# A change to a kernel

A Trainium2 kernel in Tile. Each change is traced through the code before it is run; then its result is given, and at the end why.

## The inputs

From the reference program:

~~~python
D_MODEL = 1024
BATCH = 1
SEQ = 256
DEPTH = 4
N_MIXERS = 3
BLOCK = 128
N_BUCKETS = 32
MAX_DISTANCE = 128
N_BIAS_CH = 16
DA_HEADS = 8
DA_QK_DIM = 64
DA_V_DIM = 2 * DA_QK_DIM
SB_HEADS = 16
SB_DIM = D_MODEL // SB_HEADS
SW_Q_HEADS = 16
SW_KV_HEADS = 4
SW_DIM = 64
SW_WINDOW = 128
D_FF = 2752
CONV_W = 3
EPS = 1e-6
NEG = -1e30
N_A = (DEPTH + 2) // 3
N_B = (DEPTH + 1) // 3
N_C = DEPTH // 3
DEPTH_2 = 1
PLE_DIM = 256
D_POOL = 512
POOL_WINDOWS = (2, 4, 8, 16)
N_POOL_GROUPS = len(POOL_WINDOWS)
POOL_GROUP = D_POOL // N_POOL_GROUPS
D_ATTN = D_MODEL - D_POOL
N_HEADS = 8
HEAD_DIM = D_ATTN // N_HEADS
MOBA_BLOCK = 256
MOBA_TOPK = 3
Q_CHUNK = 32
NUM_BUCKETS = 32
D_FF_2 = 2816
CONV_WIDTH = 3
D_IN = D_POOL + 3 * D_ATTN
_drawn_inputs = setup_inputs
def setup_inputs(seed=0):
    out = dict(first_inputs(seed))
    for name, value in second_inputs(seed + 1).items():
        if name != "x":
            out[name + "_2"] = value
    return out
def setup_inputs(seed=0):
    import zlib
    import numpy as np
    out = dict(_drawn_inputs(seed))
    spreads = {}
    factors = {'sw_sinks': 4.085, 'conv_b_2': 5.066}
    for name, (base, spread) in spreads.items():
        noise = np.random.default_rng([zlib.crc32(name.encode()), seed]).standard_normal(out[name].shape)
        drawn = base * np.exp(spread * noise) if base else spread * noise
        out[name] = __import__('jax').numpy.asarray(drawn.astype(out[name].dtype))
    for name, factor in factors.items():
        out[name] = (out[name] * factor).astype(out[name].dtype)
    return out
~~~

## The kernel

This version passes the check below.

~~~python
import math
from contextlib import ExitStack
import numpy as np
import concourse.bass as bass
import concourse.tile as tile
from concourse import mybir
F32 = mybir.dt.float32
F32R = mybir.dt.float32r
BF16 = mybir.dt.bfloat16
AF = mybir.ActivationFunctionType
OP = mybir.AluOpType
PSUM = bass.MemoryType.PSUM
DRAM = bass.MemoryType.DRAM
P = 128
S = 256
D = 1024
KT = 8
EPS = 1e-6
BIG = 1e30
DEPTH = 4
F1, F2 = 2752, 2816
NB = 22
HALF = F1 - 21 * P
RAW_BUFS = 3
HL_BUFS = 5
AHEAD = 3
BOOST = 300
PUMP = 8
NBOTH = 3
NS = 4
TAIL = 6
C_ANORM, C_FNORM = 0, 32
C_GMIX, C_GFFN = 64, 72
C_SUBLN = 80
C_PSCALE = 82
C_CONV = 88
C_CONV2 = C_CONV + DEPTH * NB * 8
N_PAR = C_CONV2 + NB * 4
K_ID, K_TRI, K_ONES, K_MASK, K_FIX = 0, 128, 256, 384, 768
N_CONST = 832
def w_stationary(w, cols):
    a = np.concatenate([w[:, c] for c in cols], axis=1)
    n = a.shape[1]
    return a.reshape(KT, P, n).transpose(1, 0, 2).reshape(P, KT * n)
def x_stationary(w, kt0, nkt, c0, c1):
    a = w[kt0 * P:(kt0 + nkt) * P, c0:c1]
    return a.reshape(nkt, P, c1 - c0).transpose(1, 0, 2).reshape(P, nkt * (c1 - c0))
def sl(a, n=P):
    return slice(a, a + n)
def qkv_pairs(out, w, nv, q0, k0, v0, npair):
    def vhalf(h):
        for kt0 in (0, 4):
            out.append(x_stationary(w, kt0, 4, v0 + 512 * h, v0 + 512 * h + 512))
    vhalf(0)
    for b in range(npair):
        if b == 4 and nv == 2:
            vhalf(1)
        out.append(w_stationary(w, [sl(q0 + b * P), sl(k0 + b * P)]))
def ffn_chunks(out, w_up, w_down, f):
    wd = w_down
    if f == F1:
        wd = np.concatenate([w_down, w_down[21 * P:]], axis=0)
    for i in range(NB):
        if f == F1 and i == 21:
            out.append(w_stationary(w_up, [slice(i * P, f), slice(f + i * P, 2 * f)]))
        else:
            out.append(w_stationary(w_up, [sl(i * P), sl(f + i * P)]))
        if 2 <= i < NB - 2 and i % 2 == 0:
            out.append(x_stationary(wd, i - 2, 2, 0, D))
    out.append(x_stationary(wd, NB - 4, 2, 0, D))
    out.append(x_stationary(wd, NB - 2, 2, 0, D))
def pack_weights(a):
    out = []
    for layer in range(DEPTH):
        mixer, slot = layer % 3, layer // 3
        if mixer == 0:
            qkv_pairs(out, a["da_w_qkv"][slot], 2, 0, 1024, 2048, 8)
        elif mixer == 1:
            qkv_pairs(out, a["sb_w_qkv"][slot], 2, 0, 1024, 2048, 8)
        else:
            w = a["sw_w_qkv"][slot]
            out.append(x_stationary(w, 0, KT, 1280, 1536))
            out.append(w_stationary(w, [sl(1024), sl(1152)]))
            for c in range(4):
                out.append(w_stationary(w, [sl(256 * c), sl(256 * c + P)]))
        for kt0 in range(0, KT, 2):
            out.append(x_stationary(a["w_o"][layer], kt0, 2, 0, D))
        ffn_chunks(out, a["ffn_w_up"][layer], a["ffn_w_down"][layer], F1)
    w = a["w_in_2"][0]
    qkv_pairs(out, w, 1, 512, 1024, 1536, 4)
    for c in range(2):
        out.append(w_stationary(w, [sl(256 * c), sl(256 * c + P)]))
    for kt0 in (4, 6, 0, 2):
        out.append(x_stationary(a["w_out_2"][0], kt0, 2, 0, D))
    ffn_chunks(out, a["w_up_2"][0], a["w_down_2"][0], F2)
    out.append(x_stationary(a["w_ple_2"][0], 0, 2, 0, D))
    for kt0 in range(0, KT, 2):
        out.append(x_stationary(a["w_ple_gate_2"][0], kt0, 2, 0, D))
    flat = np.empty((sum(c.shape[1] for c in out) * P,), np.float32)
    at = 0
    for c in out:
        flat[at:at + c.size].reshape(c.shape)[...] = c
        at += c.size
    return flat, [c.shape[1] for c in out]
def pack_params(a):
    par = np.zeros((P, N_PAR), np.float32)
    def cols(at, v):
        par[:, at:at + v.size // P] = v.reshape(-1, P).T
    cols(C_ANORM, a["attn_norm"])
    cols(C_FNORM, a["ffn_norm"])
    cols(C_GMIX, a["g_mix_pre_2"])
    cols(C_GFFN, a["g_ffn_pre_2"])
    cols(C_SUBLN, a["da_subln"])
    cols(C_PSCALE, a["pool_scale_2"])
    for layer in range(DEPTH):
        cw = np.concatenate([a["ffn_conv_w"][layer], a["ffn_conv_b"][layer][None]], axis=0)
        for i in range(NB):
            at = C_CONV + (layer * NB + i) * 8
            if i == 21:
                par[:, at:at + 4] = np.concatenate([cw[:, i * P:F1], cw[:, F1 + i * P:]], axis=1).T
            else:
                par[:, at:at + 4] = cw[:, sl(i * P)].T
                par[:, at + 4:at + 8] = cw[:, sl(F1 + i * P)].T
    cw = np.concatenate([a["conv_w_2"][0], a["conv_b_2"]], axis=0)
    for i in range(NB):
        par[:, C_CONV2 + 4 * i:C_CONV2 + 4 * i + 4] = cw[:, sl(i * P)].T
    return par
def bucket(d):
    if d < 16:
        return max(d, 0)
    return min(16 + int(math.log(d / 16) / math.log(8) * 16), 31)
def constants():
    c = np.zeros((P, N_CONST), np.float32)
    i = np.arange(P)
    c[:, K_ID:K_ID + P] = np.eye(P)
    c[:, K_TRI:K_TRI + P] = i[:, None] >= i[None]
    c[:, K_ONES:K_ONES + P] = 1.0
    diag = np.where(i[:, None] < i[None], 0.0, -BIG)
    c[:, K_MASK:K_MASK + P] = diag
    c[:, K_MASK + 2 * P:K_MASK + 3 * P] = diag
    for g, w in enumerate((2, 4, 8, 16)):
        t = np.arange(16)
        c[:, K_FIX + 16 * g:K_FIX + 16 * g + 16] = w / np.minimum(t + 1, w)
    onehot = np.zeros((33, 768), np.float32)
    for m in range(384):
        dist = 255 - m
        onehot[bucket(dist) if dist >= 0 else 32, m] = 1.0
        onehot[bucket(dist) if 0 <= dist < 128 else 32, 384 + m] = 1.0
    return c, onehot
class Weights:
    def __init__(self, nc, src, cols, raw, hl):
        self.nc, self.src, self.cols, self.raw, self.hl = nc, src, cols, raw, hl
        self.at = [0]
        for c in cols:
            self.at.append(self.at[-1] + c * P)
        self.n = len(cols)
        self.loads, self.halves = 0, 0
        self.rt, self.parts = {}, {}
        self.next = 0
        self.cur = -1
        self.gone = set()
        self.slots = []
        self.apart = {}
    def start(self, k):
        for _ in range(k):
            self._load()
    def _load(self):
        c = self.loads
        n = self.cols[c]
        t = self.raw.tile([P, 2048], F32, name=f"raw{c}", tag="raw")
        src = self.src[self.at[c]:self.at[c + 1]].rearrange("(p n) -> p n", p=P)
        step = n // NS if c == 0 else n
        for o in range(0, n, step):
            self.nc.sync.dma_start(t[:, o:o + step], src[:, o:o + step])
        self.rt[c] = t
        self.loads += 1
    def _free(self, c):
        return c in self.parts or c in self.apart or len(self.slots) < HL_BUFS or self.slots[-HL_BUFS] in self.gone
    def _split(self):
        c, h = divmod(self.halves, NS)
        if h == 0:
            assert self._free(c), c
            if c in self.apart:
                self.parts[c] = self.apart[c]
            else:
                self.slots.append(c)
                self.parts[c] = (self.hl.tile([P, 2048], F32R, name=f"wh{c}", tag="wh"),
                                 self.hl.tile([P, 2048], F32R, name=f"wl{c}", tag="wl"))
        hi, lo = self.parts[c]
        n = self.cols[c] // NS
        s = slice(h * n, h * n + n)
        self.nc.scalar.copy(hi[:, s], self.rt[c][:, s])
        self.nc.vector.tensor_sub(lo[:, s], self.rt[c][:, s], hi[:, s].bitcast(F32))
        self.halves += 1
        if h == NS - 1:
            del self.rt[c]
            if self.loads < self.n:
                self._load()
    def pump(self, k=1):
        for i in range(PUMP):
            c = self.halves // NS
            if c >= self.n or c > self.cur + AHEAD or not self._free(c):
                return
            self._split()
    def take(self):
        c = self.next
        self.next += 1
        self.cur = c
        while self.halves < NS * c + NS:
            self._split()
        return c, self.parts[c]
    def retire(self, c):
        self.gone.add(c)
        del self.parts[c]
def build(ctx, tc, nc, aps, cols, out):
    te, ve, ac, gp = nc.tensor, nc.vector, nc.scalar, nc.gpsimd
    one = ctx.enter_context(tc.tile_pool(name="one", bufs=1))
    raw = ctx.enter_context(tc.tile_pool(name="raw", bufs=RAW_BUFS))
    hl = ctx.enter_context(tc.tile_pool(name="hl", bufs=HL_BUFS))
    tmp = ctx.enter_context(tc.tile_pool(name="tmp", bufs=2))
    ps = ctx.enter_context(tc.tile_pool(name="ps", bufs=4, space=PSUM))
    dr = ctx.enter_context(tc.tile_pool(name="dr", bufs=1, space=DRAM))
    uid = [0]
    def bank(tag):
        uid[0] += 1
        return ps.tile([P, 512], F32, name=f"{tag}{uid[0]}", tag=tag)
    def tt(shape, tag, dt=F32, bufs=None):
        uid[0] += 1
        return tmp.tile(shape, dt, name=f"{tag}_{uid[0]}", tag=tag, bufs=bufs)
    x = one.tile([P, 2, D], F32, name="x")
    cst = one.tile([P, N_CONST], F32, name="cst")
    par = one.tile([P, N_PAR], F32, name="par")
    hTh = one.tile([P, KT, S], F32R, name="hTh")
    hTl = one.tile([P, KT, S], F32R, name="hTl")
    oTh = one.tile([P, KT, S], F32R, name="oTh")
    oTl = one.tile([P, KT, S], F32R, name="oTl")
    v = one.tile([P, 2, D], F32, name="v")
    bias = one.tile([P, 16, S], F32, name="bias")
    small = one.tile([P, 64], F32, name="small")
    nsink = one.tile([P, 32], F32, name="nsink")
    gp.memset(small[:, 60:62], -0.5)
    mhalf = small[:, 60:61]
    ident = cst[:, K_ID:K_ID + P]
    tri = cst[:, K_TRI:K_TRI + P]
    ones = cst[:, K_ONES:K_ONES + P]
    W = Weights(nc, aps["w"], cols, raw, hl)
    onehot = bias[0:33, 0:3, :].rearrange("p a b -> p (a b)")
    tab, ntab = bias[0:33, 3, 0:24], bias[0:33, 3, 32:56]
    lam = bias[:, 4:6, :].rearrange("p a b -> p (a b)").rearrange("p (s j d) -> p s j d", s=2, j=4)
    sk = bias[:, 6, 0:32]
    def svec(i):
        return bias[0:16, 8 + 2 * i:10 + 2 * i, :].rearrange("p a b -> p (a b)")[:, 0:384]
    nc.sync.dma_start(x[:, 0, :], aps["x"][0:P, :])
    nc.sync.dma_start(cst[:, 0:P], aps["const"][:, 0:P])
    nc.sync.dma_start(par[:, 0:C_CONV], aps["par"][:, 0:C_CONV])
    W.start(1)
    nc.sync.dma_start(x[:, 1, :], aps["x"][P:2 * P, :])
    nc.sync.dma_start(onehot, aps["onehot"])
    nc.sync.dma_start(tab[0:32, 0:16], aps["rel_bias"])
    nc.sync.dma_start(tab[0:32, 16:24], aps["rel_bias_2"])
    W.start(1)
    nc.sync.dma_start(lam, aps["da_lambda"].partition_broadcast(P))
    nc.sync.dma_start(sk, aps["sinks"].partition_broadcast(P))
    nc.sync.dma_start(cst[:, P:], aps["const"][:, P:])
    nc.sync.dma_start(par[:, C_CONV:], aps["par"][:, C_CONV:])
    W.start(1)
    lamf = small[:, 40:42]
    subln = small[:, 42:44]
    lsum, lexp = small[:, 44:48], small[:, 48:52]
    vec, skew = {}, {}
    def setup_tables():
        gp.memset(ntab[32:33, :], BIG)
        tc.keep_in_program_order(ve.tensor_scalar(ntab[0:32, :], tab[0:32, :], -1.0, None, op0=OP.mult))
        for i, (nm, c0, c1, m0) in enumerate((("da", 0, 16, 0), ("sw", 0, 16, 384), ("mo", 16, 24, 0))):
            b = bank("wk")
            te.matmul(b[:c1 - c0, :384], ntab[:, c0:c1], onehot[:, m0:m0 + 384], start=True, stop=True)
            ve.tensor_copy(svec(i)[:c1 - c0, :], b[:c1 - c0, :384])
            vec[nm] = dr.tile([16, 384], F32, name=f"vec_{nm}")
            nc.sync.dma_start(vec[nm][:c1 - c0, :], svec(i)[:c1 - c0, :])
    def setup_lambda():
        tc.keep_in_program_order(ve.tensor_scalar(nsink, sk, -1.0, None, op0=OP.mult))
        for s in range(2):
            for j in range(2):
                junk = tt([P, 64], "junk", BF16, bufs=1)
                ve.tensor_tensor_reduce(out=junk, in0=lam[:, s, 2 * j, :], in1=lam[:, s, 2 * j + 1, :], scale=1.0,
                                        scalar=0.0, op0=OP.mult, op1=OP.add,
                                        accum_out=small[:, 44 + 2 * s + j:45 + 2 * s + j])
        ac.activation(lexp, lsum, AF.Exp)
        for s in range(2):
            li = 0.8 - 0.6 * math.exp(-0.3 * (3 * s))
            ve.scalar_tensor_tensor(out=lamf[:, s:s + 1], in0=lexp[:, 2 * s:2 * s + 1], scalar=li,
                                    in1=lexp[:, 2 * s + 1:2 * s + 2], op0=OP.add, op1=OP.subtract)
            ve.tensor_scalar(subln[:, s:s + 1], par[:, C_SUBLN + s:C_SUBLN + s + 1], 1.0 - li, None, op0=OP.mult)
    def late_dma(dst, src):
        tc.keep_in_program_order(nc.scalar.dma_start(dst, src))
    def skew_bias(nm, c0, c1):
        d = vec[nm]
        if nm not in skew:
            skew[nm] = dr.tile([P, 8 if nm == "mo" else 16, S], F32, name=f"skew_{nm}")
        late_dma(skew[nm][:, c0:c1, :].rearrange("p c n -> c p n"),
                 bass.AP(tensor=d.tensor, offset=d.offset + 384 * c0 + 127, ap=[[384, c1 - c0], [-1, P], [1, S]]))
    def load_bias(nm, c0, c1):
        late_dma(bias[:, c0:c1, :], skew[nm][:, c0:c1, :])
    def xh(t, h):
        return x[:, t, 512 * h:512 * h + 512]
    class Fin:
        def __init__(self, t, acc, gain, mode="add", row=None):
            self.t, self.acc, self.gain, self.mode, self.row = t, acc, gain, mode, row
            self.ss = tt([P, 8], "ss", bufs=4)
        def square(self, src, i):
            junk = tt([P, 512], "junk", BF16, bufs=1)
            ac.activation(junk, src, AF.Square, scale=1.0 / 32.0, accum_out=self.ss[:, i:i + 1])
        def rstd(self, i):
            ss = self.ss
            ve.scalar_tensor_tensor(out=ss[:, i + 2:i + 3], in0=ss[:, i:i + 1], scalar=EPS, in1=ss[:, i + 1:i + 2],
                                    op0=OP.add, op1=OP.add)
            gp.tensor_tensor(out=ss[:, i + 3:i + 4], in0=ss[:, i + 2:i + 3], in1=mhalf, op=OP.pow)
            return ss[:, i + 3:i + 4]
        def half(self, h):
            with tc.high_priority(offset=BOOST):
                self._half(h)
        def _half(self, h):
            t = self.t
            if self.mode == "post":
                self.square(self.acc[h], h)
                return
            if self.acc is not None:
                ve.tensor_add(xh(t, h), self.acc[h], xh(t, h))
            self.square(xh(t, h), h)
        def end(self):
            with tc.high_priority(offset=BOOST):
                self._end()
        def _end(self):
            t = self.t
            r = self.rstd(0)
            if self.mode == "scale":
                for h in range(2):
                    ve.scalar_tensor_tensor(out=xh(t, h), in0=xh(t, h), scalar=r,
                                            in1=self.row[:, 512 * h:512 * h + 512], op0=OP.mult, op1=OP.mult)
                    self.square(xh(t, h), 4 + h)
                r = self.rstd(4)
            elif self.mode == "post":
                for h in range(2):
                    y = tt([P, 2, 384], "e").rearrange("p a b -> p (a b)")[:, :512]
                    ve.scalar_tensor_tensor(out=y, in0=self.acc[h], scalar=r,
                                            in1=self.row[:, 512 * h:512 * h + 512], op0=OP.mult, op1=OP.mult)
                    ve.tensor_add(xh(t, h), xh(t, h), y)
                    if self.gain is not None:
                        self.square(xh(t, h), 4 + h)
                if self.gain is None:
                    self.y = [x[:, t, S * q:S * q + S] for q in range(4)]
                    return
                r = self.rstd(4)
            self.y = []
            for q in range(4):
                y = tt([P, S], "c", bufs=4)
                ve.tensor_scalar(y, x[:, t, S * q:S * q + S], r, None, op0=OP.mult)
                self.y.append(y)
        def trans(self):
            with tc.high_priority(offset=BOOST):
                self._trans()
        def _trans(self):
            t = self.t
            for kt in range(KT):
                b = bank("wk")[:, :P]
                te.transpose(b, self.y[kt // 2][:, (kt % 2) * P:(kt % 2) * P + P], ident)
                o = (slice(None), kt, slice(t * P, t * P + P))
                if self.gain is None:
                    ac.copy(hTh[o], b)
                    ve.tensor_sub(hTl[o], b, hTh[o].bitcast(F32))
                else:
                    g = par[:, self.gain + kt:self.gain + kt + 1]
                    ac.activation(hTh[o], b, AF.Copy, scale=g)
                    ve.scalar_tensor_tensor(out=hTl[o], in0=b, scalar=g, in1=hTh[o].bitcast(F32),
                                            op0=OP.mult, op1=OP.subtract)
    def tails(mm, kts, fins, between=None):
        f0, f1 = fins
        for h in range(2):
            for i in kts[0]:
                mm(i, 0, h)
            f0.half(h)
        f0.end()
        for i in kts[1]:
            mm(i, 1, 0)
        f1.half(0)
        for i in kts[1][:-2]:
            mm(i, 1, 1)
        f0.trans()
        for i in kts[1][-2:]:
            mm(i, 1, 1)
        f1.half(1)
        f1.end()
    def block_ws(wp, n, b, dst):
        hi, lo = wp[1]
        for kt in range(KT):
            o = slice((kt * n + b * P), (kt * n + b * P) + P)
            te.matmul(dst, hi[:, o], hTh[:, kt, :], start=(kt == 0), stop=False)
            te.matmul(dst, hi[:, o], hTl[:, kt, :], start=False, stop=False)
            te.matmul(dst, lo[:, o], hTh[:, kt, :], start=False, stop=(kt == KT - 1))
    def prod_xs(dst, ah, al, wh, wl, start, stop):
        te.matmul(dst, ah, wh, start=start, stop=False)
        te.matmul(dst, ah, wl, start=False, stop=False)
        te.matmul(dst, al, wh, start=False, stop=stop)
    def v_half(dst_h, n=512, between=None):
        nchunk = KT * n // 2048
        per = KT // nchunk
        acc = [bank("acc") for _ in range(2)]
        wp = []
        for t in range(2):
            for c in range(nchunk):
                if t == 0:
                    wp.append(W.take())
                W.pump()
                hi, lo = wp[c][1]
                for k in range(per):
                    kt = c * per + k
                    if t == 0 and kt == KT - 2 and between is not None:
                        between()
                    o = slice(k * n, k * n + n)
                    s = slice(t * P, t * P + P)
                    prod_xs(acc[t][:, :n], hTh[:, kt, s], hTl[:, kt, s], hi[:, o], lo[:, o],
                            kt == 0, kt == KT - 1)
            if t == 0:
                ac.copy(v[:, t, 512 * dst_h:512 * dst_h + n], acc[t][:, :n])
            else:
                ve.tensor_copy(v[:, t, 512 * dst_h:512 * dst_h + n], acc[t][:, :n])
        for c in wp:
            W.retire(c[0])
    def scores(qt, kts, ch0):
        e = tt([P, 2, 384], "e")
        st = tt([P, 16], "st", bufs=4)
        for h in range(2):
            r = slice(64 * h, 64 * h + 64)
            b = bank("wk")
            te.matmul(b[:, 0:P], qt[r, 0:P], kts[h][r, 0:P], start=True, stop=True)
            te.matmul(b[:, P:384], qt[r, P:S], kts[h][r, 0:S], start=True, stop=True)
            for t in range(2):
                o = slice(0, P) if t == 0 else slice(P, 384)
                bs = bias[:, ch0 + h, P:S] if t == 0 else bias[:, ch0 + h, :]
                ve.tensor_tensor_reduce(out=e[:, h, o], in0=b[:, o], in1=bs, scale=1.0, scalar=3.0e38,
                                        op0=OP.add, op1=OP.min, accum_out=st[:, 2 * h + t:2 * h + t + 1])
        return e, st
    def exps(e, st, sink=None):
        if sink is not None:
            ve.tensor_tensor(out=st[:, 0:4], in0=st[:, 0:4], in1=nsink[:, sink:sink + 4], op=OP.min)
            ve.tensor_sub(st[:, 12:16], st[:, 0:4], nsink[:, sink:sink + 4])
        for h in range(2):
            for t in range(2):
                o = slice(0, P) if t == 0 else slice(P, 384)
                i = 2 * h + t
                ac.activation(e[:, h, o], e[:, h, o], AF.Exp, bias=st[:, i:i + 1], scale=-1.0,
                              accum_out=st[:, 4 + i:5 + i])
        if sink is not None:
            ac.activation(st[:, 12:16], st[:, 12:16], AF.Exp)
            ve.tensor_add(st[:, 4:8], st[:, 4:8], st[:, 12:16])
        ve.reciprocal(st[:, 8:12], st[:, 4:8])
    def transposes(a):
        b = bank("wk")
        for i in range(3):
            te.transpose(b[:, i * P:i * P + P], a[:, i * P:i * P + P], ident)
        return b
    def evac_qk(q_ps, k_ps, scale):
        q = tt([P, S], "c", bufs=4)
        k = tt([P, S], "c", bufs=4)
        ac.activation(q, q_ps, AF.Copy, scale=scale)
        ve.tensor_copy(k, k_ps)
        return q, k
    def split_oT(kt, src, scale=None):
        if scale is None:
            ac.copy(oTh[:, kt, :], src)
            ve.tensor_sub(oTl[:, kt, :], src, oTh[:, kt, :].bitcast(F32))
        else:
            ac.activation(oTh[:, kt, :], src, AF.Copy, scale=scale)
            ve.scalar_tensor_tensor(out=oTl[:, kt, :], in0=src, scalar=scale, in1=oTh[:, kt, :].bitcast(F32),
                                    op0=OP.mult, op1=OP.subtract)
    def qk_unit(k, st, scale):
        def first():
            wp = W.take()
            W.pump()
            st[k] = {"wp": wp, "q": bank("acc")}
            block_ws(wp, S, 0, st[k]["q"][:, :S])
        def second():
            W.pump()
            u = st[k]
            kb = bank("acc")
            block_ws(u["wp"], S, 1, kb[:, :S])
            W.retire(u["wp"][0])
            u["q"], u["k"] = evac_qk(u["q"][:, :S], kb[:, :S], scale)
        return [first, second]
    class Out:
        def __init__(self, order):
            self.order = order
            self.acc = None
            self.wp = {}
            self.done = [0, 0]
        def mm(self, i, t, h):
            c = i // 2
            if c not in self.wp:
                self.wp[c] = W.take()
            n, (hi, lo) = self.wp[c]
            kt = self.order[i]
            s = slice(t * P, t * P + P)
            o = slice((i % 2) * D + 512 * h, (i % 2) * D + 512 * h + 512)
            prod_xs(self.acc[t][h], oTh[:, kt, s], oTl[:, kt, s], hi[:, o], lo[:, o], i == 0, i == KT - 1)
            if t == 1 and h == 1 and i % 2 == 1:
                W.retire(n)
        def go(self, t, n=1):
            for _ in range(n):
                if self.acc is None:
                    self.acc = [[bank("acc") for _ in range(2)] for _ in range(2)]
                i = self.done[t]
                W.pump()
                for h in range(2):
                    self.mm(i, t, h)
                self.done[t] += 1
        def both(self):
            self.go(0)
            if self.done[1] < NBOTH:
                self.go(1)
        def end(self, fins):
            tails(self.mm, [range(self.done[t], KT) for t in range(2)], fins(self.acc))
    def pair_stages(mixer, slot, st):
        if mixer in ("da", "sw", "mo"):
            def s1(k):
                u = st[k]
                ch = 2 * k
                u["e"], u["st"] = scores(u["q"], u["kk"] if mixer == "sw" else [u["k"], u["k"]], ch)
                exps(u["e"], u["st"], 4 * k if mixer == "sw" else None)
                e, s = u["e"], u["st"]
                if mixer == "da":
                    ve.tensor_scalar(s[:, 12:14], s[:, 10:12], lamf[:, slot:slot + 1], None, op0=OP.mult)
                    a = e[:, 0, :]
                    for t in range(2):
                        o = slice(0, P) if t == 0 else slice(P, 384)
                        ve.tensor_scalar(e[:, 1, o], e[:, 1, o], s[:, 12 + t:13 + t], None, op0=OP.mult)
                        ve.scalar_tensor_tensor(out=a[:, o], in0=e[:, 0, o], scalar=s[:, 8 + t:9 + t],
                                                in1=e[:, 1, o], op0=OP.mult, op1=OP.subtract)
                    u["a"] = [a]
                else:
                    for h in range(2):
                        for t in range(2):
                            o = slice(0, P) if t == 0 else slice(P, 384)
                            ve.tensor_scalar(e[:, h, o], e[:, h, o], s[:, 8 + 2 * h + t:9 + 2 * h + t], None,
                                             op0=OP.mult)
                    u["a"] = [e[:, 0, :], e[:, 1, :]]
            def s2(k):
                u = st[k]
                u["aT"] = []
                both = tt([P, 2, 384], "n")
                for i, a in enumerate(u["a"]):
                    b = transposes(a)
                    aT = both[:, i, :]
                    (ac.copy if i == 0 else ve.tensor_copy)(aT, b[:, :384])
                    u["aT"].append(aT)
        if mixer == "da":
            def s3(k):
                u = st[k]
                aT = u["aT"][0]
                f = slice(k * P, k * P + P)
                b = bank("wk")
                te.matmul(b[:, 0:P], aT[:, 0:P], v[:, 0, f], start=True, stop=True)
                te.matmul(b[:, P:S], aT[:, P:S], v[:, 0, f], start=True, stop=False)
                te.matmul(b[:, P:S], aT[:, S:384], v[:, 1, f], start=False, stop=True)
                s = u["st"]
                for t in range(2):
                    junk = tt([P, 512], "junk", BF16, bufs=1)
                    ac.activation(junk[:, :P], b[:, t * P:t * P + P], AF.Square, scale=P ** -0.5,
                                  accum_out=s[:, t:t + 1])
                ve.tensor_scalar(s[:, 2:4], s[:, 0:2], EPS, None, op0=OP.add)
                gp.tensor_tensor(out=s[:, 4:6], in0=s[:, 2:4], in1=small[:, 60:62], op=OP.pow)
                on = tt([P, S], "on")
                for t in range(2):
                    ve.tensor_scalar(on[:, t * P:t * P + P], b[:, t * P:t * P + P], s[:, 4 + t:5 + t], None,
                                     op0=OP.mult)
                u["on"] = on
            def s4(k):
                u = st.pop(k)
                b = bank("wk")
                for t in range(2):
                    te.transpose(b[:, t * P:t * P + P], u["on"][:, t * P:t * P + P], ident)
                split_oT(k, b[:, :S], subln[:, slot:slot + 1])
            return s1, s2, s3, s4
        def av(k, aTs, vcols, kt):
            b = bank("wk")
            for h in range(2):
                aT = aTs[h]
                r = slice(64 * h, 64 * h + 64)
                c = vcols[h]
                te.matmul(b[r, 0:S], v[:, 0, c], aT[:, 0:S], start=True, stop=False)
                te.matmul(b[r, P:S], v[:, 1, c], aT[:, S:384], start=False, stop=True)
            split_oT(kt, b[:, :S])
        if mixer in ("sw", "mo"):
            def s3(k):
                u = st.pop(k)
                if mixer == "sw":
                    c = slice(64 * (k // 2), 64 * (k // 2) + 64)
                    av(k, u["aT"], [c, c], k)
                else:
                    av(k, u["aT"], [slice(P * k + 64 * h, P * k + 64 * h + 64) for h in range(2)], 4 + k)
            return s1, s2, s3, None
        mask = cst[:, K_MASK:K_MASK + 384]
        def s1(k):
            u = st[k]
            z = tt([P, 2, 384], "e")
            t_ = tt([P, 2, 384], "n")
            nl = t_
            for h in range(2):
                r = slice(64 * h, 64 * h + 64)
                b = bank("wk")
                te.matmul(b[:, 0:S], u["k"][r, 0:P], u["q"][r, 0:S], start=True, stop=True)
                te.matmul(b[:, S:384], u["k"][r, P:S], u["q"][r, P:S], start=True, stop=True)
                ve.tensor_add(z[:, h, :], b[:, :384], mask)
            ac.activation(t_, z, AF.Abs)
            if k == 0:
                tc.keep_in_program_order(ac.preload_act_table_set("natural_log_exp_and_others"))
            ac.activation(t_, t_, AF.Exp, scale=-1.0)
            ac.activation(t_, t_, AF.Ln, bias=1.0)
            ve.scalar_tensor_tensor(out=nl.rearrange("p h n -> p (h n)"), in0=z.rearrange("p h n -> p (h n)"),
                                    scalar=0.0, in1=t_.rearrange("p h n -> p (h n)"), op0=OP.max, op1=OP.add)
            u["z"], u["nl"] = z, nl
        def s2(k):
            u = st[k]
            z, nl = u["z"], u["nl"]
            for h in range(2):
                b = bank("wk")
                te.matmul(b[:, 0:384], tri, nl[:, h, :], start=True, stop=False)
                te.matmul(b[:, P:S], ones, nl[:, h, S:384], start=False, stop=True)
                ve.tensor_sub(z[:, h, :], z[:, h, :], b[:, :384])
            ac.activation(z, z, AF.Exp)
        def s3(k):
            u = st.pop(k)
            z = u["z"]
            av(k, [z[:, 0, :], z[:, 1, :]], [slice(P * k + 64 * h, P * k + 64 * h + 64) for h in range(2)], k)
        return s1, s2, s3, None
    def attention(units, stages, n, before, outp):
        s1, s2, s3, s4 = stages
        def run(f, k):
            if f is not None and 0 <= k < n:
                f(k)
        for k in range(n):
            for f in before.get(k, ()):
                f()
            units[k][0]()
            run(s3, k - 3)
            run(s1, k - 1)
            if len(units[k]) > 1:
                units[k][1]()
            run(s4, k - 3)
            run(s2, k - 2)
        outp.both()
        run(s3, n - 3)
        run(s1, n - 1)
        outp.both()
        run(s4, n - 3)
        run(s2, n - 2)
        outp.both()
        run(s3, n - 2)
        outp.both()
        run(s4, n - 2)
        run(s2, n - 1)
        outp.go(0)
        run(s3, n - 1)
        outp.go(0)
        run(s4, n - 1)
    def ffn(c0, second, hooks, fins, trans1):
        f_half = not second
        pend, wd = {}, {}
        W.apart[W.next + NB + NB // 2 - 1] = tuple(o.rearrange("p k n -> p (k n)") for o in (oTh, oTl))
        def conv(src, at, n=P):
            c = tt([P, S], "c", bufs=4)
            pw = [par[:, at + j:at + j + 1] for j in range(4)]
            ac.activation(c, src, AF.Identity, bias=pw[3], scale=pw[2])
            for j, d in ((1, 1), (0, 2)):
                ve.scalar_tensor_tensor(out=c[:, d:], in0=src[:, :S - d], scalar=pw[j], in1=c[:, d:],
                                        op0=OP.mult, op1=OP.add)
            return c
        def up(i):
            wp = W.take()
            W.pump()
            if f_half and i == NB - 1:
                b = bank("wk")
                block_ws(wp, P, 0, b[:, :S])
                W.pump()
                W.retire(wp[0])
                c = conv(b[:, :S], c0 + 8 * i)
                cv = tt([P, S], "c", bufs=4)
                ac.copy(cv[0:64, :], c[64:P, :])
                ac.activation(c[0:64, :], c[0:64, :], AF.Silu)
                ve.tensor_mul(cv[0:64, :], c[0:64, :], cv[0:64, :])
                gh = tt([P, S], "gh", F32R, bufs=TAIL)
                gl = tt([P, S], "gl", F32R, bufs=TAIL)
                ac.copy(gh[0:64, :], cv[0:64, :])
                ac.copy(gl[0:64, :], cv[0:64, :])
                ve.tensor_sub(gl[64:P, :], cv[0:64, :], gh[0:64, :].bitcast(F32))
                pend[i] = (gh, gl)
                return
            bg, bv = bank("wk"), bank("wk")
            W.pump()
            block_ws(wp, S, 0, bg[:, :S])
            g = conv(bg[:, :S], c0 + (4 if second else 8) * i)
            W.pump()
            block_ws(wp, S, 1, bv[:, :S])
            W.retire(wp[0])
            gate(i, g, bv)
        def first_ups(trans1):
            wps = []
            us_ = [tt([P, 2, 384], "e").rearrange("p a b -> p (a b)")[:, :512] for _ in range(2)]
            def part(i, t):
                hi, lo = wps[i][1]
                b = bank("acc")
                for kt in range(KT):
                    s = slice(t * P, t * P + P)
                    o = slice(kt * S, kt * S + S)
                    prod_xs(b[:, :S], hTh[:, kt, s], hTl[:, kt, s], hi[:, o], lo[:, o], kt == 0, kt == KT - 1)
                (ac.copy if (i + t) % 2 == 0 else ve.tensor_copy)(us_[t][:, S * i:S * i + S], b[:, :S])
            for i in range(2):
                wps.append(W.take())
                part(i, 0)
            trans1()
            for i in range(2):
                part(i, 1)
                W.retire(wps[i][0])
                W.pump()
                bs = []
                for j in range(2):
                    b = bank("wk")
                    for t in range(2):
                        te.transpose(b[:, t * P:t * P + P], us_[t][:, S * i + P * j:S * i + P * j + P], ident)
                    bs.append(b)
                    if j == 0:
                        g = conv(b[:, :S], c0 + (4 if second else 8) * i)
                gate(i, g, bs[1])
        def gate(i, g, bv):
            if second:
                ac.activation(g, g, AF.Gelu_apprx_tanh)
                pr = g
                ve.tensor_mul(pr, bv[:, :S], g)
            else:
                ac.activation(g, g, AF.Silu)
                c = conv(bv[:, :S], c0 + 8 * i + 4)
                pr = g
                ve.tensor_mul(pr, c, g)
            gh = tt([P, S], "gh", F32R, bufs=TAIL)
            gl = tt([P, S], "gl", F32R, bufs=TAIL)
            ac.copy(gh, pr)
            ve.tensor_sub(gl, pr, gh.bitcast(F32))
            pend[i] = (gh, gl)
        def mm(i, t, h):
            c = i // 2
            if c not in wd:
                wd[c] = W.take()
            n, (hi, lo) = wd[c]
            gh, gl = pend[i]
            s = slice(t * P, t * P + P)
            o = slice((i % 2) * D + 512 * h, (i % 2) * D + 512 * h + 512)
            if f_half and i == NB - 1:
                te.matmul(acc[t][h], gl[:, s], hi[:, o], start=False, stop=False)
                te.matmul(acc[t][h], gh[0:64, s], lo[0:64, o], start=False, stop=True)
            else:
                prod_xs(acc[t][h], gh[:, s], gl[:, s], hi[:, o], lo[:, o], i == 0, i == NB - 1)
            if t == 1 and h == 1 and i % 2 == 1:
                W.retire(n)
        def down(i, t):
            for h in range(2):
                mm(i, t, h)
        first_ups(trans1)
        acc = [[bank("acc") for _ in range(2)] for _ in range(2)]
        for i in range(2, NB):
            up(i)
            if i in hooks:
                hooks[i]()
            if 2 <= i < NB - 2:
                down(i - 2, 0)
                if i - 2 < NB - TAIL:
                    down(i - 2, 1)
        down(NB - 4, 0)
        down(NB - 3, 0)
        t1 = list(range(NB - TAIL, NB))
        while len(t1) > TAIL - 1:
            down(t1.pop(0), 1)
        tails(mm, [[NB - 2, NB - 1], t1], fins(acc))
    fin = [Fin(t, None, C_ANORM) for t in range(2)]
    for t in range(2):
        for h in range(2):
            fin[t].half(h)
        fin[t].end()
        if t == 0:
            fin[0].trans()
    setup_tables()
    skew_bias("da", 0, 4)
    trans1 = fin[1].trans
    for layer in range(DEPTH):
        mixer = ("da", "sb", "sw")[layer % 3]
        slot = layer // 3
        st = {}
        order = list(range(KT))
        if mixer in ("da", "sb"):
            v_half(0, between=trans1)
            if layer == 0:
                setup_lambda()
            units = [qk_unit(k, st, -0.125 if mixer == "da" else 0.125) for k in range(8)]
            before = {4: [lambda: v_half(1)]}
            if layer == 0:
                before[1] = [lambda: load_bias("da", 0, 4), lambda: skew_bias("da", 4, 16)]
                before[2] = [lambda: load_bias("da", 4, 16)]
        else:
            v_half(0, 256, between=trans1)
            kd = [v[:, g // 2, S + S * (g % 2):2 * S + S * (g % 2)] for g in range(4)]
            def k_block():
                wp = W.take()
                for b in range(2):
                    W.pump()
                    p_ = bank("acc")
                    block_ws(wp, S, b, p_[:, :S])
                    for half in range(2):
                        src = p_[64 * half:64 * half + 64, :S]
                        ac.copy(kd[2 * b + half][0:64, :], src)
                        ve.tensor_copy(kd[2 * b + half][64:P, :], src)
                W.retire(wp[0])
            hold = {}
            def q_unit(k):
                def f():
                    if k % 2 == 0:
                        hold[0] = W.take()
                    W.pump()
                    b = bank("acc")
                    block_ws(hold[0], S, k % 2, b[:, :S])
                    if k % 2 == 1:
                        W.retire(hold[0][0])
                    q = tt([P, S], "c", bufs=4)
                    ac.activation(q, b[:, :S], AF.Copy, scale=-0.125)
                    st[k] = {"q": q, "kk": [kd[k // 2], kd[k // 2]]}
                return [f]
            units = [q_unit(k) for k in range(8)]
            before = {0: [k_block]}
        outp = Out(list(range(KT)))
        attention(units, pair_stages(mixer, slot, st), 8, before, outp)
        keep = {}
        def fins_attn(acc):
            keep[0] = [Fin(t, acc[t], C_FNORM + 8 * layer) for t in range(2)]
            return keep[0]
        outp.end(fins_attn)
        trans1 = keep[0][1].trans
        hooks = {}
        if layer == 0:
            hooks[4] = lambda: skew_bias("sw", 0, 16)
            hooks[8] = lambda: skew_bias("mo", 0, 8)
            hooks[12] = lambda: load_bias("sw", 0, 16)
        elif layer == 2:
            hooks[4] = lambda: load_bias("da", 0, 16)
        elif layer == 3:
            frow = bias[:, 8:12, :].rearrange("p a b -> p (a b)")
            mrow = bias[:, 12:16, :].rearrange("p a b -> p (a b)")
            wpool = v[:, 1, 512:D].rearrange("p (g d) -> p g d", g=4)
            def late():
                load_bias("mo", 0, 8)
                late_dma(frow, aps["rows"][0, :].partition_broadcast(P))
                late_dma(mrow, aps["rows"][1, :].partition_broadcast(P))
                late_dma(wpool, aps["w_pool"])
            hooks[4] = late
        def fins_ffn(acc):
            if layer < DEPTH - 1:
                keep[0] = [Fin(t, acc[t], C_ANORM + 8 * layer + 8) for t in range(2)]
            else:
                keep[0] = [Fin(t, acc[t], C_GMIX, "scale", frow) for t in range(2)]
            return keep[0]
        ffn(C_CONV + layer * NB * 8, False, hooks, fins_ffn, trans1)
        trans1 = keep[0][1].trans
    st = {}
    v_half(0, between=trans1)
    units = [qk_unit(k, st, -0.125) for k in range(4)]
    s1, s2, s3, _ = pair_stages("mo", 0, st)
    us = {}
    def pool_in(g):
        def f():
            if g % 2 == 0:
                us["wp"] = W.take()
            W.pump()
            b = bank("acc")
            block_ws(us["wp"], S, g % 2, b[:, :S])
            if g % 2 == 1:
                W.retire(us["wp"][0])
            u = tt([P, S], "c", bufs=4)
            ac.copy(u, b[:, :S])
            w, cur = 1, u
            while w < (2, 4, 8, 16)[g]:
                nx = tt([P, S], "on")
                ve.tensor_copy(nx[:, 0:w], cur[:, 0:w])
                ve.tensor_add(nx[:, w:], cur[:, w:], cur[:, :S - w])
                w, cur = 2 * w, nx
            ve.tensor_mul(cur[:, :16], cur[:, :16], cst[:, K_FIX + 16 * g:K_FIX + 16 * g + 16])
            m = u
            ve.scalar_tensor_tensor(out=m, in0=cur, scalar=1.0 / w, in1=u, op0=OP.mult, op1=OP.subtract)
            us[g] = m
        return f
    def pool_out(g):
        b = bank("wk")
        te.matmul(b[:, :S], wpool[:, g, :], us[g], start=True, stop=True)
        split_oT(g, b[:, :S], par[:, C_PSCALE + g:C_PSCALE + g + 1])
    for k in range(4):
        units[k][0]()
        if k >= 1:
            s1(k - 1)
        if k >= 3:
            s3(k - 3)
        units[k][1]()
        if k >= 2:
            s2(k - 2)
    pool_in(0)()
    s1(3)
    s3(1)
    pool_in(1)()
    s2(2)
    pool_in(2)()
    s3(2)
    s2(3)
    pool_in(3)()
    s3(3)
    pool_out(0)
    outp = Out([4, 5, 6, 7, 0, 1, 2, 3])
    outp.both()
    pool_out(1)
    outp.both()
    pool_out(2)
    outp.both()
    pool_out(3)
    outp.both()
    def fins_mix(acc):
        keep[0] = [Fin(t, acc[t], C_GFFN, "post", mrow) for t in range(2)]
        return keep[0]
    outp.end(fins_mix)
    trans1 = keep[0][1].trans
    grow = bias[:, 8:12, :].rearrange("p a b -> p (a b)")
    pT = bias[:, 0:2, :]
    pl = v
    pTh, pTl = [tt([P, 2, 384], "n", F32R).rearrange("p a b -> p (a b)")[:, :512]
                .rearrange("p (a b) -> p a b", a=2) for _ in range(2)]
    def load_late():
        late_dma(grow, aps["rows"][2, :].partition_broadcast(P))
        late_dma(pT, aps["pT"])
    def split_p():
        ac.copy(pTh, pT)
        ve.tensor_sub(pTl, pT, pTh.bitcast(F32))
    def fins_f(acc):
        keep[0] = [Fin(t, acc[t], None, "post", grow) for t in range(2)]
        return keep[0]
    ffn(C_CONV2, True, {4: load_late, 8: split_p}, fins_f, trans1)
    def ple(t, wp):
        hi, lo = wp[1]
        for h in range(2):
            b = bank("wk")
            for kt in range(2):
                o = slice(kt * D + 512 * h, kt * D + 512 * h + 512)
                s = slice(t * P, t * P + P)
                prod_xs(b, pTh[:, kt, s], pTl[:, kt, s], hi[:, o], lo[:, o], kt == 0, kt == 1)
            (ac.copy if h == 0 else ve.tensor_copy)(pl[:, t, 512 * h:512 * h + 512], b)
    wp = W.take()
    for t in range(2):
        W.pump()
        ple(t, wp)
    W.retire(wp[0])
    keep[0][1].trans()
    gacc = [[bank("acc") for _ in range(2)] for _ in range(2)]
    gw = []
    def gate_mm(t, kt, h):
        hi, lo = gw[kt // 2][1]
        s = slice(t * P, t * P + P)
        o = slice((kt % 2) * D + 512 * h, (kt % 2) * D + 512 * h + 512)
        prod_xs(gacc[t][h], hTh[:, kt, s], hTl[:, kt, s], hi[:, o], lo[:, o], kt == 0, kt == KT - 1)
    def gate_out(t, h, n):
        for c in range(512 * h, 512 * h + 512, n):
            o = slice(c, c + n)
            g = tt([P, 2, 384], "e").rearrange("p a b -> p (a b)")[:, :n]
            ac.activation(g, gacc[t][h][:, c - 512 * h:c - 512 * h + n], AF.Sigmoid)
            ve.tensor_mul(g, g, pl[:, t, o])
            ve.tensor_add(g, g, x[:, t, o])
            nc.sync.dma_start(out[t * P:t * P + P, o], g)
    for kt in range(KT):
        if kt % 2 == 0:
            gw.append(W.take())
        W.pump()
        for h in range(2):
            gate_mm(0, kt, h)
    for h in range(2):
        gate_out(0, h, 512)
    for h in range(2):
        for kt in range(KT):
            gate_mm(1, kt, h)
        gate_out(1, h, 512 if h == 0 else 256)
def kernel(**inputs):
    import concourse.bacc as bacc
    from concourse.bass_utils import run_bass_kernel_spmd
    a = {k: np.asarray(v) for k, v in inputs.items()}
    w, cols = pack_weights(a)
    c, onehot = constants()
    arrays = {
        "w": w,
        "x": np.ascontiguousarray(a["x"][0]),
        "par": pack_params(a),
        "const": c,
        "onehot": onehot,
        "rel_bias": np.ascontiguousarray(a["rel_bias"]),
        "rel_bias_2": np.ascontiguousarray(a["rel_bias_2"]),
        "da_lambda": np.ascontiguousarray(a["da_lambda"]),
        "sinks": np.repeat(a["sw_sinks"][0], 2),
        "rows": np.concatenate([a["final_norm"][None], a["g_mix_post_2"], a["g_ffn_post_2"]], axis=0),
        "w_pool": np.ascontiguousarray(a["w_pool_2"][0].transpose(1, 0, 2)),
        "pT": np.ascontiguousarray(a["p_2"][0, 0].reshape(S, 2, P).transpose(2, 1, 0)),
    }
    nc = bacc.Bacc("TRN2", target_bir_lowering=False, num_devices=1)
    aps = {n: nc.dram_tensor(f"in_{n}_dram", v.shape, mybir.dt.from_np(v.dtype), kind="ExternalInput").ap()
           for n, v in arrays.items()}
    out = nc.dram_tensor("out_0_dram", (S, D), F32, kind="ExternalOutput").ap()
    with tile.TileContext(nc) as tc, ExitStack() as ctx:
        build(ctx, tc, nc, aps, cols, out)
    r = run_bass_kernel_spmd(nc, [{f"in_{n}_dram": v for n, v in arrays.items()}], core_ids=[0])
    return r.results[0]["out_0_dram"].reshape(1, S, D)
~~~

## The check

Each version is built for the chip and then run in the instruction-level simulator with its race detector on. The run must end, and the outputs must be finite and agree with the reference within bounds. A version can fail by a data race, a semaphore race, a deadlock, NaN or inf, wrong values, a read of memory that it has not written, or a refusal by the build. The simulator fills memory that was never written with NaN and refuses most reads of bytes that still belong to an earlier tile. Tile gives a tile its slot at its first write; tiles of one tag take their slots in the order in which the code first writes them, while other ready work may be reordered; a deadlock over slots is found when the kernel is built. The race detector takes semaphore waits and drains, with what follows from them, as order. Queue order serves between TensorE's matmuls and transposes, except in the row-tile case below; on another engine it does not order a compute instruction's write after an earlier compute instruction's read, whatever the distance. It also counts as data races, when nothing orders them, two engines on one PSUM bank and 32-partition quadrant, reads included; two matmuls from different row tiles of one tiling mode into one bank and quadrant; and two Pool instructions in which different Q7 cores both read or both write the same 16 partitions, the cores being counted from each operand's start partition. A wait on an engine's compute instruction covers its earlier compute instructions. Most reads of SBUF or PSUM bytes last written under another tensor's name are refused, padding included.

## Change 1, to the kernel above

~~~diff
--- before.py
+++ after.py
@@ -426,14 +426,36 @@
                 ve.tensor_copy(v[:, t, 512 * dst_h:512 * dst_h + n], acc[t][:, :n])
         for c in wp:
             W.retire(c[0])
-    def scores(qt, kts, ch0):
+    def stacked(src, scale):
+        st_ = [tt([P, S], f"g{i}", F32R, bufs=TAIL) for i in range(2)]
+        for h in range(2):
+            r = slice(64 * h, 64 * h + 64)
+            o = slice(64 - 64 * h, P - 64 * h)
+            ac.activation(st_[h][r, :], src[r, :], AF.Copy, scale=scale)
+            ve.scalar_tensor_tensor(out=st_[h][o, :], in0=src[r, :], scalar=scale, in1=st_[h][r, :].bitcast(F32),
+                                    op0=OP.mult, op1=OP.subtract)
+        return st_
+    def doubled(src, scale, h, lo):
+        r = slice(64 * h, 64 * h + 64)
+        o = slice(64 - 64 * h, P - 64 * h)
+        d = tt([P, S], f"g{h}", F32R, bufs=TAIL)
+        ac.activation(d[r, :], src[r, :], AF.Copy, scale=scale)
+        ac.activation(d[o, :], src[r, :], AF.Copy, scale=scale)
+        for x_ in lo:
+            ve.scalar_tensor_tensor(out=x_, in0=src[r, :], scalar=scale, in1=d[r, :].bitcast(F32),
+                                    op0=OP.mult, op1=OP.subtract)
+        return d
+    def product(dst, stk, dbl, low, h, so, mo):
+        r = slice(64 * h, 64 * h + 64)
+        te.matmul(dst, stk[h][:, so], dbl[h][:, mo], start=True, stop=False)
+        te.matmul(dst, stk[h][r, so], low[h][r, mo], start=False, stop=True)
+    def scores(qs, kd_, kl, ch0):
         e = tt([P, 2, 384], "e")
         st = tt([P, 16], "st", bufs=4)
         for h in range(2):
-            r = slice(64 * h, 64 * h + 64)
             b = bank("wk")
-            te.matmul(b[:, 0:P], qt[r, 0:P], kts[h][r, 0:P], start=True, stop=True)
-            te.matmul(b[:, P:384], qt[r, P:S], kts[h][r, 0:S], start=True, stop=True)
+            product(b[:, 0:P], qs, kd_, kl, h, slice(0, P), slice(0, P))
+            product(b[:, P:384], qs, kd_, kl, h, slice(P, S), slice(0, S))
             for t in range(2):
                 o = slice(0, P) if t == 0 else slice(P, 384)
                 bs = bias[:, ch0 + h, P:S] if t == 0 else bias[:, ch0 + h, :]
@@ -459,12 +481,11 @@
         for i in range(3):
             te.transpose(b[:, i * P:i * P + P], a[:, i * P:i * P + P], ident)
         return b
-    def evac_qk(q_ps, k_ps, scale):
-        q = tt([P, S], "c", bufs=4)
-        k = tt([P, S], "c", bufs=4)
-        ac.activation(q, q_ps, AF.Copy, scale=scale)
-        ve.tensor_copy(k, k_ps)
-        return q, k
+    def evac_qk(stk, s_scale, dbl, d_scale):
+        qs = stacked(stk, s_scale)
+        low = tt([P, S], "g0", F32R, bufs=TAIL)
+        ds = [doubled(dbl, d_scale, h, [low[64 * h:64 * h + 64, :]]) for h in range(2)]
+        return qs, ds, [low, low]
     def split_oT(kt, src, scale=None):
         if scale is None:
             ac.copy(oTh[:, kt, :], src)
@@ -485,7 +506,11 @@
             kb = bank("acc")
             block_ws(u["wp"], S, 1, kb[:, :S])
             W.retire(u["wp"][0])
-            u["q"], u["k"] = evac_qk(u["q"][:, :S], kb[:, :S], scale)
+            qb = u["q"][:, :S]
+            if scale < 0:
+                u["qs"], u["kk"], u["kl"] = evac_qk(qb, scale, kb[:, :S], 1.0)
+            else:
+                u["ks"], u["qq"], u["ql"] = evac_qk(kb[:, :S], 1.0, qb, scale)
         return [first, second]
     class Out:
         def __init__(self, order):
@@ -524,7 +549,7 @@
             def s1(k):
                 u = st[k]
                 ch = 2 * k
-                u["e"], u["st"] = scores(u["q"], u["kk"] if mixer == "sw" else [u["k"], u["k"]], ch)
+                u["e"], u["st"] = scores(u["qs"], u["kk"], u["kl"], ch)
                 exps(u["e"], u["st"], 4 * k if mixer == "sw" else None)
                 e, s = u["e"], u["st"]
                 if mixer == "da":
@@ -605,10 +630,9 @@
             t_ = tt([P, 2, 384], "n")
             nl = t_
             for h in range(2):
-                r = slice(64 * h, 64 * h + 64)
                 b = bank("wk")
-                te.matmul(b[:, 0:S], u["k"][r, 0:P], u["q"][r, 0:S], start=True, stop=True)
-                te.matmul(b[:, S:384], u["k"][r, P:S], u["q"][r, P:S], start=True, stop=True)
+                product(b[:, 0:S], u["ks"], u["qq"], u["ql"], h, slice(0, P), slice(0, S))
+                product(b[:, S:384], u["ks"], u["qq"], u["ql"], h, slice(P, S), slice(P, S))
                 ve.tensor_add(z[:, h, :], b[:, :384], mask)
             ac.activation(t_, z, AF.Abs)
             if k == 0:
@@ -687,8 +711,8 @@
                 ac.copy(cv[0:64, :], c[64:P, :])
                 ac.activation(c[0:64, :], c[0:64, :], AF.Silu)
                 ve.tensor_mul(cv[0:64, :], c[0:64, :], cv[0:64, :])
-                gh = tt([P, S], "gh", F32R, bufs=TAIL)
-                gl = tt([P, S], "gl", F32R, bufs=TAIL)
+                gh = tt([P, S], "g0", F32R, bufs=TAIL)
+                gl = tt([P, S], "g1", F32R, bufs=TAIL)
                 ac.copy(gh[0:64, :], cv[0:64, :])
                 ac.copy(gl[0:64, :], cv[0:64, :])
                 ve.tensor_sub(gl[64:P, :], cv[0:64, :], gh[0:64, :].bitcast(F32))
@@ -740,8 +764,8 @@
                 c = conv(bv[:, :S], c0 + 8 * i + 4)
                 pr = g
                 ve.tensor_mul(pr, c, g)
-            gh = tt([P, S], "gh", F32R, bufs=TAIL)
-            gl = tt([P, S], "gl", F32R, bufs=TAIL)
+            gh = tt([P, S], "g0", F32R, bufs=TAIL)
+            gl = tt([P, S], "g1", F32R, bufs=TAIL)
             ac.copy(gh, pr)
             ve.tensor_sub(gl, pr, gh.bitcast(F32))
             pend[i] = (gh, gl)
@@ -805,7 +829,7 @@
                 before[2] = [lambda: load_bias("da", 4, 16)]
         else:
             v_half(0, 256, between=trans1)
-            kd = [v[:, g // 2, S + S * (g % 2):2 * S + S * (g % 2)] for g in range(4)]
+            kd, klow = [], []
             def k_block():
                 wp = W.take()
                 for b in range(2):
@@ -813,9 +837,9 @@
                     p_ = bank("acc")
                     block_ws(wp, S, b, p_[:, :S])
                     for half in range(2):
-                        src = p_[64 * half:64 * half + 64, :S]
-                        ac.copy(kd[2 * b + half][0:64, :], src)
-                        ve.tensor_copy(kd[2 * b + half][64:P, :], src)
+                        low = tt([P, S], f"g{half}", F32R, bufs=TAIL)
+                        kd.append(doubled(p_[:, :S], 1.0, half, [low[0:64, :], low[64:P, :]]))
+                        klow.append(low)
                 W.retire(wp[0])
             hold = {}
             def q_unit(k):
@@ -827,9 +851,7 @@
                     block_ws(hold[0], S, k % 2, b[:, :S])
                     if k % 2 == 1:
                         W.retire(hold[0][0])
-                    q = tt([P, S], "c", bufs=4)
-                    ac.activation(q, b[:, :S], AF.Copy, scale=-0.125)
-                    st[k] = {"q": q, "kk": [kd[k // 2], kd[k // 2]]}
+                    st[k] = {"qs": stacked(b[:, :S], -0.125), "kk": [kd[k // 2]] * 2, "kl": [klow[k // 2]] * 2}
                 return [f]
             units = [q_unit(k) for k in range(8)]
             before = {0: [k_block]}
~~~

### Trace

1. The hunks, in order.
- New `stacked`, `doubled`, `product`: [128,256] F32R tiles in tags `g0`/`g1` (`bufs=TAIL`=6). ScalarE and VectorE read an `acc` bank, and each `product` is two matmuls into a `wk` bank.
- `scores` calls `product` twice per head, on columns 0:128 and 128:384.
- `evac_qk` returns stacked tiles, doubled tiles and one `low`. It no longer uses tag `c`.
- `qk_unit.second` chooses the roles by the sign of `scale`.
- `s1` for da/sw/mo passes `qs`, `kk`, `kl`.
- `s1` for sb calls `product` on columns 0:256 and 256:384.
- FFN tags `gh`/`gl` become `g0`/`g1` (two hunks).
- sw: `kd` moves from `v` into pool tiles, `klow` is new, and `q_unit` uses `stacked`.

2. Is the arithmetic unchanged? For h=0, r=0:64 and o=64:128. For h=1, r=64:128 and o=0:64. `st_[h][r]` holds hi of the scaled head h and `st_[h][o]` holds lo. `d` holds hi of the other operand in both halves. The K=128 matmul gives hi·hi + lo·hi. The K=64 matmul `stk[h][r, so], low[h][r, mo]` adds hi·lo. Only lo·lo is dropped, a product of two rounding residues. Both copies in `d` come from `src[r, :]` with the same scale, so they hold equal values.

3. Are the roles right? da and mo pass −0.125, so q is stacked and stationary and k is moving: q[0:128]×k[0:128], then q[128:256]×k[0:256], as in the removed lines. sb passes +0.125 and calls `evac_qk(kb[:, :S], 1.0, qb, scale)`, so k is stationary: k[0:128]×q[0:256] fills 256 columns and k[128:256]×q[128:256] fills 128. Widths and the place of the scale agree with the old code.

4. sw indices. `k_block` appends in the order (b,half) = (0,0),(0,1),(1,0),(1,1), so the list index is 2b+half, the old index. `before = {0: [k_block]}` fills the lists before `units[0][0]` reads `kd[0]`. k=0 uses head 0, k=3 head 1, k=7 head 3. `low[0:64]` and `low[64:P]` are both written from `src[r]`, so either query head finds lo at its own rows.

5. Is anything read unwritten? `st_[h]` and `d` are read on 128 partitions, and rows r and o are both written under the tile's own name over all 256 columns. In `evac_qk`, head h writes `low[64h:64h+64]` and `product` reads exactly those rows. In the FFN half block, `gh` is written on 0:64 and read as `gh[0:64, s]`, and `gl` is written on 0:64 and 64:128. Sharing slots with attention tiles exposes no stale bytes.

6. Can one group clear another's written-bits? The Trainium skill, PSUM — Partial Sum Buffer, states that a first matmul clears the bits of the whole bank on the quadrants written, but not the data. The order in `b` is: start on 0:128, accumulate on 0:128, start on 128:384, accumulate on 128:384. The first group is complete before the second start, and matmuls start and finish in program order. Its data survive for the `tensor_tensor_reduce`. The sb bank has the same structure.

7. Row tiles. One bank takes K=128 matmuls and K=64 matmuls that all start at partition 64h, so there is one row tile in the 64-row mode. The other head takes its own `bank("wk")`, and two live tiles never share a bank. A slot is reused only after the VectorE read of the earlier tile, which itself waits on that tile's matmuls. The counted case is two different row tiles of one tiling mode in one bank, and that pair does not arise.

8. Two engines on the `acc` bank. ScalarE and VectorE both read `src`. Each VectorE op also reads the hi that ScalarE wrote, and Tile serialises any same-bank pair of engines within one tensor. That covers the h=1 `activation` that follows the h=0 VectorE read.

9. Operand legality. Each `scalar_tensor_tensor` has one PSUM input and one SBUF input, both starting at 64h, with an immediate scalar. The Trainium skill, VectorE: DVE Perf Modes, ties the hang and the refusal to two SBUF inputs with different starts, and only one SBUF input exists here. Outputs go to SBUF starting at 0 or 64. In `product`, `lhsT` and `rhs` of the K=64 matmul share start 64h, which the Trainium skill, TensorE: Matmul & The Clock Gate, lists among the legal tile positions. On a float32r K=64 matmul at row 64, or with 128 moving columns, the Trainium skill does not say. This stays a small open risk of refusal.

10. Space. `g0` and `g1` replace `gh` and `gl` with the same shape, type and 6 buffers: 2×6×1024 bytes per partition before and after. No tag is added.

11. Slots in da/sb/mo. Each unit takes three `g0` tiles (`st_[0]`, `d`, `low`) and two `g1` tiles. The code order is `units[k][0]`, `s1(k-1)`, `units[k][1]`. Units 0 and 1 fill the six `g0` slots. Unit 2 needs unit 0's slots, released by the matmuls of `s1(0)`, written before `units[1][1]`. Unit 7 needs unit 5's, released by `s1(5)`. The four `acc` banks of `outp.both()` wait only on evacuations of earlier units (in mo, of `pool_in`), and those have their slots. No cycle forms.

12. Slots in sw, the tight case. `k_block` holds four tiles per tag: `g0` has d and low of heads 0 and 2, `g1` those of heads 1 and 3. Two slots remain per tag. qs(0) and qs(1) take them, giving 6 of 6. qs(2) needs a release. `s1(0)` is written right after `units[1][0]`, needs only qs(0), head 0 and `wk` banks, and frees qs(0) in both tags. qs(3) takes what `s1(1)` frees, which also includes head 0's two `g0` tiles. `s1(3)` frees head 1's `g1` tiles, and from k=5 both tags have spare slots. This relies on Tile drawing any freed slot from the tag's free pool, which is how its scheduler allocates. A strict rotation would make the `g1` tile of qs(2) wait on head 1's `d`, which `s1(2)` still reads, and that would be a cycle.

13. Phase boundaries. The first FFN `gate` writes `g0`/`g1` after the last `s1` has been written, and `s1` does not depend on the FFN. FFN tiles are last read in `tails`, ahead of the next layer's first evacuation. Within the FFN the peak is blocks 16 to 21, six per tag, equal to `TAIL`.

14. Removed code. The copies into `v` columns 256:768 go away. sw's `av` reads columns 0:256 only, and later layers rewrite `v` in `v_half` before reading it. No hand-written wait is removed.

15. Weighing. No fault is certain. The riskiest new access is the write of qs(2) in sw with all six slots of `g1` taken. It is closed by `run(s1, k - 1)` following `units[k][0]()`, which frees qs(0) before unit 2. A slot deadlock and a builder refusal of the float32r row-64 matmul are the remaining possibilities. The version is expected to pass.

Verdict before the run: it passes the check (chance of passing: 80 in 100).

### Result

The version passed the check.

## Why change 1 passed

A near version deadlocked:

~~~text
DeadlockException: Deadlock detected!
Tile g1_726_7476 (needed by I-7479, InstActivation from kernel.py::434) is waiting for a slot of tag 'g1' of pool 'tmp' (bufs=6); all of that tag's slots are held by g1_715_7389, g1_717_7395, g1_718_7396, g1_720_7426, g1_722_7432, g1_723_7433.
Tile acc755_7714 (needed by I-7715, InstMatmult from kernel.py::397) is waiting for a slot of tag 'acc' of pool 'ps' (bufs=4); all of that tag's slots are held by acc724_7450, acc727_7481, acc734_7553, acc744_7624.
[cut]
~~~

From that version to this one:

~~~diff
--- before.py
+++ after.py
@@ -838,5 +838,5 @@
                     block_ws(wp, S, b, p_[:, :S])
                     for half in range(2):
-                        low = tt([P, S], "g1", F32R, bufs=TAIL)
+                        low = tt([P, S], f"g{half}", F32R, bufs=TAIL)
                         kd.append(doubled(p_[:, :S], 1.0, half, [low[0:64, :], low[64:P, :]]))
                         klow.append(low)
~~~

The tightest place is the slot count of `g0` and `g1` (`bufs=TAIL`, six each) in the sw layer. The rule comes from the message and the code: a tile waits for a free slot of its tag, and a slot returns only after the last use of the tile that holds it. `k_block` keeps eight tiles alive into the score matmuls, a `d` and a `low` for each of four heads. `low = tt([P, S], f"g{half}", ...)` splits them four and four. That leaves two slots per tag for `stacked`, and `run(s1, k - 1)` recycles those.

The near version put every `low` in `"g1"`: four `low` tiles plus the `d` of heads 1 and 3 make six, the number of holders listed, g1_715_7389 to g1_723_7433. By the `uid` count, the waiter g1_726_7476 is likely `st_[1]` of the first `q_unit`. Its slot can be freed only by `product`, which in `s1(0)` reads that same tile and is queued ahead of all later score matmuls. The `acc` line is a consequence: acc724_7450 and the next three banks are likely units 0 to 3, never fully evacuated, so acc755_7714 waits.

The build finds this cycle. The simulator pass settles nothing about the chip (not run).

The trace in hindsight. The forecast was right. Step 12 decided it: four held tiles per tag, two spare, six at qs(1), all confirmed on recount. Step 15 credited `run(s1, k - 1)`; the near version shows the `f"g{half}"` split is needed too, which step 12 had counted.

One false phrase, in step 12: "needs only qs(0), head 0 and `wk` banks". `s1(0)` also takes an `e` and an `st` tile and reads `bias` and `nsink`. None waits on a `g0` or `g1` slot, so the finding stands.

Step 12 rested on builder behaviour outside the kernel, that any freed slot is reused. The pass settles this, since rotation would have deadlocked at qs(2). It also settles step 9's doubt: the build accepts the float32r K=64 matmul at row 64.

To carry over. When a change moves long-lived tiles into a tag that per-iteration tiles also use, count per tag the tiles held across the loop plus those live until the first release, and compare with `bufs`. Check that the instruction that frees a slot does not read the tile waiting for it.
